# A change to a kernel

A Trainium2 kernel in Tile. Each change is traced through the code before it is run; then its result is given, and at the end why.

## The inputs

From the reference program:

~~~python
D_MODEL = 1024
BATCH = 1
SEQ = 512
DEPTH = 1
CHUNK = 64
Q_BLOCK = 128
N_MEM = 256
HEAD_DIM = 64
A_HEADS = 4
A_QK_DIM = HEAD_DIM
A_V_DIM = 2 * HEAD_DIM
B_HEADS = 8
B_DIM = HEAD_DIM
B_LEFT_CHUNKS = 8
B_BAND = B_LEFT_CHUNKS + 1
REL_CLIP = 128
C_HEADS = 4
C_DIM = 128
D_FF = 2816
ROPE_THETA = 10000.0
EPS = 1e-6
NEG = -1e30
N_BRANCH = 3
A_Q = A_HEADS * 2 * A_QK_DIM
A_V = A_HEADS * A_V_DIM
B_W = B_HEADS * B_DIM
C_W = C_HEADS * C_DIM
BRANCH_W = 512
IN_COLS = 2 * A_Q + A_V + 3 * B_W + C_W
kernel_name = "hybrid_streaming_diff_chunk_mem_layer"
_first_inputs = setup_inputs
_narrow_inputs = setup_inputs
~~~

The reference program's inputs, by name, type and shape:

~~~text
x: float32 [1, 512, 1024]
mem: float32 [1, 256, 1024]
ffn1_norm: float32 [1, 1024]
ffn1_wg: float32 [1, 1024, 2816]
ffn1_wu: float32 [1, 1024, 2816]
ffn1_wd: float32 [1, 2816, 1024]
mix_norm: float32 [1, 1024]
w_in: float32 [1, 1024, 3584]
a_q_norm: float32 [1, 64]
a_k_norm: float32 [1, 64]
a_lambda: float32 [1, 4, 64]
a_sub_norm: float32 [1, 128]
b_q_norm: float32 [1, 64]
b_k_norm: float32 [1, 64]
b_rel_bias: float32 [1, 8, 257]
mem_norm: float32 [1, 1024]
w_mem_kv: float32 [1, 1024, 1024]
c_q_norm: float32 [1, 128]
c_k_norm: float32 [1, 128]
w_gate: float32 [1, 1024, 3072]
b_gate: float32 [1, 3072]
w_branch: float32 [1, 3, 512, 1024]
w_out: float32 [1, 1024, 1024]
ffn2_norm: float32 [1, 1024]
ffn2_wg: float32 [1, 1024, 2816]
ffn2_wu: float32 [1, 1024, 2816]
ffn2_wd: float32 [1, 2816, 1024]
final_norm: float32 [1, 1024]
~~~

## The kernel

This version passes the check below.

~~~python
import math
from contextlib import ExitStack
import numpy as np
import concourse.bass as bass
import concourse.tile as tile
from concourse import mybir
from concourse.masks import make_identity
from concourse._compat import with_exitstack
F32 = mybir.dt.float32
F32R = mybir.dt.float32r
AF = mybir.ActivationFunctionType
ALU = mybir.AluOpType
AX = mybir.AxisListType
PSUM = bass.MemoryType.PSUM
P = 128
D = 1024
S = 512
NT = S // P
ND = D // P
DFF = 2816
NF = DFF // P
NM = 256
NMT = NM // P
EPS = 1e-6
NEG = -1e30
AHEAD = 600
LAMBDA_INIT = 0.8 - 0.6 * math.exp(-0.3 * 0)
C_SCALE = 128 ** -0.5
@with_exitstack
def layer_kernel(ctx: ExitStack, tc: tile.TileContext, a: dict, out: bass.AP):
    nc = tc.nc
    base = ctx.enter_context(tc.tile_pool(name="base", bufs=1))
    pp = ctx.enter_context(tc.tile_pool(name="pp", bufs=1, space=PSUM, reuse_waits="tile"))
    BANKS = {"s": 2, "g": 2, "p": 1, "o": 1, "t": 2}
    def f32(ap):
        return ap.bitcast(F32)
    def bank(tag):
        return pp.tile([P, 512], F32, tag=tag, name="ps_" + tag, bufs=BANKS[tag])
    turn = [0]
    def pair():
        tags = (("s", "s"), ("g", "g"), ("p", "o"))[turn[0] % 3]
        turn[0] += 1
        return [bank(t) for t in tags]
    def buf4k(name):
        return base.tile([P, 1024], F32, tag="raw", name=name, bufs=5)
    def split(raw, hi, lo):
        nc.scalar.copy(out=hi, in_=raw)
        nc.vector.tensor_tensor(out=lo, in0=raw, in1=f32(hi), op=ALU.subtract)
    norm_pool = [None]
    def scratch(name):
        pool, tag, bufs = norm_pool[0]
        return pool.tile([P, 1024], F32, tag=tag, name=name, bufs=bufs)
    def load(src, n):
        raw = buf4k("wraw")[:, :n]
        dst = raw
        if len(src.shape) == 3:
            dst = raw.rearrange("p (a b) -> p a b", a=src.shape[1])
        nc.sync.dma_start(out=dst, in_=src)
        return raw
    def weight(src, n, pool=None, tags=("whi", "wlo"), bufs=4):
        raw = load(src, n)
        hi, lo = ((pool or base).tile([P, 1024], F32R, tag=t, name=t, bufs=bufs)[:, :n] for t in tags)
        split(raw, hi, lo)
        return hi, lo
    def mm3(ps, st, mv, first, last):
        nc.tensor.matmul(ps, lhsT=st[0], rhs=mv[0], start=first, stop=False)
        nc.tensor.matmul(ps, lhsT=st[0], rhs=mv[1], start=False, stop=False)
        return nc.tensor.matmul(ps, lhsT=st[1], rhs=mv[0], start=False, stop=last)
    def tiny(name, n=8, bufs=4):
        return base.tile([P, 8], F32, tag="y_" + name, name=name, bufs=bufs)[:, :n]
    def rsqrt(ms, who=""):
        n = ms.shape[-1]
        rs = tiny("rs" + who, n)
        nc.gpsimd.tensor_tensor(out=rs, in0=ms, in1=mhalf[:, :n], op=ALU.pow)
        return rs
    def rsqrt_mean(ss, n, inv, who):
        ms = tiny("ms" + who, n)
        nc.vector.tensor_scalar(out=ms, in0=ss, scalar1=inv, scalar2=EPS, op0=ALU.mult, op1=ALU.add)
        return rsqrt(ms, who)
    def load_gain(name):
        g = scratch("gain")
        nc.sync.dma_start(out=g, in_=a[name].partition_broadcast(P))
        return g
    def square_half(src, dump, ss):
        nc.scalar.activation(out=dump, in_=src, func=AF.Square, scale=1.0 / 32.0, accum_out=ss)
    def norm_half(xn, src, rs, gain, dh):
        d = slice(dh * 512, dh * 512 + 512)
        nc.vector.scalar_tensor_tensor(out=xn[:, d], in0=src[:, d], scalar=rs, in1=gain[:, d],
                                       op0=ALU.mult, op1=ALU.mult)
    def transpose_half(xn, hh, hl, t, dh):
        ps = bank("t")
        for k in range(4):
            c = (dh * 4 + k) * P
            nc.tensor.transpose(ps[:, k * P:(k + 1) * P], xn[:, c:c + P], ident)
        cols = slice(t * P, (t + 1) * P)
        split(ps.rearrange("p (k t) -> p k t", k=4), hh[:, dh * 4:dh * 4 + 4, cols], hl[:, dh * 4:dh * 4 + 4, cols])
    def norm_T(src, ss, gain, h, t):
        ms = tiny("ms", 1)
        nc.vector.tensor_scalar(out=ms, in0=ss[:, 0:1], scalar1=EPS, scalar2=ss[:, 1:2], op0=ALU.add, op1=ALU.add)
        rs = rsqrt(ms)
        xn = scratch("xn")
        for dh in range(2):
            norm_half(xn, src, rs, gain, dh)
            transpose_half(xn, h[0], h[1], t, dh)
    def rows_T(src, gain, h, t):
        ss = tiny("ss", 2)
        dump = scratch("sq")
        for dh in range(2):
            d = slice(dh * 512, dh * 512 + 512)
            square_half(src[:, d], dump[:, d], ss[:, dh:dh + 1])
        norm_T(src, ss, gain, h, t)
    def new_hT():
        hh = base.tile([P, ND, S], F32R, tag="hh", name="hh")
        hl = base.tile([P, ND, S], F32R, tag="hl", name="hl")
        return hh, hl
    memp = tc.tile_pool(name="memp", bufs=1, reuse_waits="tile")
    mem_pool = memp.__enter__()
    norm_pool[0] = (mem_pool, "norm", 3)
    x_dram = nc.dram_tensor("x_mid", (S, D), F32, kind="Internal").ap()
    x_sb = base.tile([P, NT, D], F32, tag="xy", name="x_sb")
    x_v = a["x"].rearrange("(t p) d -> p t d", p=P)
    for t in range(NT):
        nc.sync.dma_start(out=x_sb[:, t, :], in_=x_v[:, t, :])
        if t == 0:
            gain1 = load_gain("ffn1_norm")
    ident = base.tile([P, P], F32, name="ident")
    make_identity(nc, ident)
    identr = base.tile([P, P], F32R, name="identr")
    nc.vector.tensor_copy(out=identr, in_=ident)
    mhalf = base.tile([P, 8], F32, name="mhalf")
    nc.vector.memset(mhalf, -0.5)
    def add_product(x_sb, stat, nk, w, scale, after=None, rest_tags=None):
        chunks = [(k, min(2, nk - k)) for k in range(0, nk, 2)]
        ntail = 3
        sss = {}
        for dh in range(2):
            d = slice(dh * 512, dh * 512 + 512)
            acc = pair() + pair()
            def chunk(c, *where):
                k0, n = c
                src = w[k0 * P:(k0 + n) * P, d].rearrange("(k p) d -> p k d", p=P)
                return weight(src, n * 512, *where)
            def mms(t, c, wc):
                k0, n = c
                for k in range(n):
                    mm3(acc[t], stat(k0 + k, t), (wc[0][:, k * 512:k * 512 + 512], wc[1][:, k * 512:k * 512 + 512]),
                        k0 + k == 0, k0 + k == nk - 1)
            for c in chunks[:-ntail]:
                wc = chunk(c)
                for t in range(NT):
                    mms(t, c, wc)
            where = [(base, rest_tags, 2)] * 2 + [()] if rest_tags else [()] * ntail
            rest = [(c, chunk(c, *wh)) for c, wh in zip(chunks[-ntail:], where)]
            for t in range(NT):
                for c, wc in rest:
                    mms(t, c, wc)
                nc.vector.scalar_tensor_tensor(out=x_sb[:, t, d], in0=acc[t], scalar=scale, in1=x_sb[:, t, d],
                                               op0=ALU.mult, op1=ALU.add)
                if after:
                    if dh == 0:
                        sss[t] = tiny("sst", 2)
                    square_half(x_sb[:, t, d], acc[t], sss[t][:, dh:dh + 1])
                    if dh == 1:
                        after(t, sss[t])
    def ffn(pre, x_sb, h, after, between=None):
        w1 = a[pre + "_w1"]
        wd = a[pre + "_wd"]
        hh, hl = h
        nf = NF // 2
        with tc.tile_pool(name=pre, bufs=1, reuse_waits="tile") as fp:
            for half in range(2):
                f0 = half * nf
                gt = []
                def up_mm(ps, w, c0, c1):
                    for k in range(ND):
                        o = slice(k * P, (k + 1) * P)
                        mm3(ps[:, c0:c1], (w[0][:, o], w[1][:, o]), (hh[:, k, c0:c1], hl[:, k, c0:c1]),
                            k == 0, k == ND - 1)
                def finish(ps_g, ps_u):
                    sg = fp.tile([P, S], F32, tag="sg", name="sg", bufs=2)
                    nc.scalar.activation(out=sg, in_=ps_g, func=AF.Silu)
                    pr = fp.tile([P, S], F32, tag="pr", name="pr", bufs=2)
                    nc.vector.tensor_tensor(out=pr, in0=sg, in1=ps_u, op=ALU.mult)
                    gh = fp.tile([P, S], F32R, tag="gh", name="gh", bufs=nf)
                    gl = fp.tile([P, S], F32R, tag="gl", name="gl", bufs=nf)
                    split(pr, gh, gl)
                    gt.append((gh, gl))
                ft = 0
                while ft < nf:
                    group = 2 if half == 0 and ft == 0 else 1
                    ws, pss = [], []
                    for i in range(group):
                        ws.append([weight(w1[f0 + ft + i, j], 1024) for j in range(2)])
                        pss.append(pair())
                    for c0, c1 in [(0, 256), (256, 512)] if group == 2 else [(0, 512)]:
                        for i in range(group):
                            for j in range(2):
                                up_mm(pss[i][j], ws[i][j], c0, c1)
                    for i in range(group):
                        finish(*pss[i])
                    ft += group
                def stat(k, t):
                    return tuple(g[:, t * P:(t + 1) * P] for g in gt[k])
                add_product(x_sb, stat, nf, wd[f0 * P:(f0 + nf) * P, :], 0.5, after if half else None)
                if half == 0 and between:
                    between()
    mT = [mem_pool.tile([P, ND, NM], F32R, name=n) for n in ("mh", "ml")]
    def mem_rows():
        gain = load_gain("mem_norm")
        for t in range(NMT):
            mt = scratch("mt")
            nc.sync.dma_start(out=mt, in_=a["mem"][t * P:(t + 1) * P, :])
            rows_T(mt, gain, mT, t)
    h1 = new_hT()
    for t in range(NT):
        rows_T(x_sb[:, t, :], gain1, h1, t)
    mix_in = {}
    def row_mix(t, ss):
        if t == 0:
            mix_in["g"] = load_gain("mix_norm")
            mix_in["h"] = new_hT()
        norm_T(x_sb[:, t, :], ss, mix_in["g"], mix_in["h"], t)
        nc.sync.dma_start(out=x_dram[t * P:(t + 1) * P, :], in_=x_sb[:, t, :])
    ffn("ffn1", x_sb, h1, row_mix, between=mem_rows)
    h2 = mix_in["h"]
    def heads(ap, n):
        return ap.rearrange("p (h d) -> p h d", h=n)
    def rows_product(acc, actT, w, c0, **where):
        for c in range(4):
            wc = weight(w[c * 256:(c + 1) * 256, c0:c0 + 512].rearrange("(k p) n -> p k n", p=P), 1024, **where)
            for t, ps in enumerate(acc):
                for j in range(2):
                    k, o = 2 * c + j, slice(j * 512, j * 512 + 512)
                    mm3(ps, tuple(m[:, k, t * P:(t + 1) * P] for m in actT), (wc[0][:, o], wc[1][:, o]),
                        k == 0, k == ND - 1)
        return acc
    def head_norm(src, dst, sq):
        nh, hd = src.shape[1], src.shape[2]
        nc.scalar.activation(out=sq, in_=src, func=AF.Square)
        ss = tiny("hss", nh)
        nc.vector.tensor_reduce(out=ss, in_=sq, axis=AX.X, op=ALU.add)
        rs = rsqrt_mean(ss, nh, 1.0 / hd, "h")
        nc.vector.tensor_tensor(out=dst, in0=src, in1=rs.unsqueeze(2).broadcast_to([P, nh, hd]), op=ALU.mult)
    def norm4(ps, yn, sq, gain):
        head_norm(heads(ps, 4), heads(yn, 4), heads(sq, 4))
        v = heads(yn, 4)
        nc.vector.tensor_tensor(out=v, in0=v, in1=gain.unsqueeze(1).broadcast_to([P, 4, 128]), op=ALU.mult)
        return yn
    def split_heads(ps, dst, cols):
        for h in range(4):
            split(ps[:, h * P:(h + 1) * P], dst[h][0][:, cols], dst[h][1][:, cols])
    def heads_T(yn, dst, cols):
        ps = bank("t")
        for h in range(4):
            nc.tensor.transpose(ps[:, h * P:(h + 1) * P], yn[:, h * P:(h + 1) * P], ident)
        split_heads(ps, dst, cols)
    mem_w = dict(pool=mem_pool, tags=("mwh", "mwl"), bufs=2)
    gck = mem_pool.tile([P, P], F32, name="gck")
    nc.sync.dma_start(out=gck, in_=a["c_k_norm"].partition_broadcast(P))
    mkT = [base.tile([P, 4, NM], F32R, tag="w4", name=n, bufs=2) for n in ("mkh", "mkl")]
    mk_ps = rows_product([bank("s") for _ in range(NMT)], mT, a["w_mem_kv"], 0, **mem_w)
    for t in range(NMT):
        yn = mem_pool.tile([P, 512], F32, tag="mk", name="mk", bufs=3)
        sq = mem_pool.tile([P, 512], F32, tag="mk", name="mksq", bufs=3)
        heads_T(norm4(mk_ps[t], yn, sq, gck), [(mkT[0][:, h, :], mkT[1][:, h, :]) for h in range(4)],
                slice(t * P, (t + 1) * P))
    cq_ps = rows_product([bank(t) for t in ("g", "g", "p", "o")], h2, a["w_in"], 3072)
    mv_ps = rows_product([bank("s") for _ in range(NMT)], mT, a["w_mem_kv"], 512, **mem_w)
    mv = base.tile([P, NMT, 512], F32, tag="kx", name="mv", bufs=2)
    for t in range(NMT):
        nc.scalar.copy(out=mv[:, t, :], in_=mv_ps[t])
    memp.__exit__(None, None, None)
    norm_pool[0] = (base, "raw", 5)
    y_sb = base.tile([P, ND, S], F32, tag="xy", name="y_sb")
    mix = tc.tile_pool(name="mix", bufs=1, reuse_waits="tile")
    mp = mix.__enter__()
    def bcast(name, src, n):
        g = mp.tile([P, n], F32, name=name)
        nc.sync.dma_start(out=g, in_=src.partition_broadcast(P))
        return g
    gcq = bcast("gcq", a["c_q_norm"], 128)
    gsub = bcast("gsub", a["a_sub_norm"], 128)
    nc.vector.tensor_scalar(out=gsub, in0=gsub, scalar1=1.0 - LAMBDA_INIT, scalar2=None, op0=ALU.mult)
    gb = mp.tile([P, 2, 64], F32, name="gb")
    ga = mp.tile([P, 2, 64], F32, name="ga")
    for g, pre in ((ga, "a"), (gb, "b")):
        nc.sync.dma_start(out=g[:, 0, :], in_=a[pre + "_q_norm"].partition_broadcast(P))
        nc.sync.dma_start(out=g[:, 1, :], in_=a[pre + "_k_norm"].partition_broadcast(P))
        nc.vector.tensor_scalar(out=g[:, 0, :], in0=g[:, 0, :], scalar1=0.125, scalar2=None, op0=ALU.mult)
    cg = mp.tile([P, NT, 2, 64], F32, name="cg")
    sg = mp.tile([P, NT, 2, 64], F32, name="sg")
    rope = a["rope"].rearrange("(t p) c j -> p t c j", p=P)
    for c in range(2):
        nc.sync.dma_start(out=cg[:, :, c, :], in_=rope[:, :, 0, :])
        nc.sync.dma_start(out=sg[:, :, c, :], in_=rope[:, :, 1, :])
        nc.gpsimd.tensor_tensor(out=cg[:, :, c, :], in0=cg[:, :, c, :],
                                in1=ga[:, c, :].unsqueeze(1).broadcast_to([P, NT, 64]), op=ALU.mult)
        for hf in range(2):
            o, i = slice(hf * 32, hf * 32 + 32), slice(32 - hf * 32, 64 - hf * 32)
            nc.gpsimd.tensor_tensor(out=sg[:, :, c, o], in0=sg[:, :, c, o],
                                    in1=ga[:, c, i].unsqueeze(1).broadcast_to([P, NT, 32]), op=ALU.mult)
    la = mp.tile([P, 2, 2, 64], F32, tag="y2", name="la", bufs=2)
    nc.sync.dma_start(out=la, in_=a["a_lambda"].rearrange("(u v) d -> u v d", u=2).partition_broadcast(P))
    lp = mp.tile([P, 2, 64], F32, tag="yb", name="lp", bufs=1)
    nc.vector.tensor_tensor(out=lp, in0=la[:, :, 0, :], in1=la[:, :, 1, :], op=ALU.mult)
    le = mp.tile([P, 4], F32, name="le")
    nc.vector.tensor_reduce(out=le[:, 0:2], in_=lp, axis=AX.X, op=ALU.add)
    nc.scalar.activation(out=le[:, 0:2], in_=le[:, 0:2], func=AF.Exp)
    nlam = le[:, 2:3]
    nc.vector.tensor_scalar(out=nlam, in0=le[:, 1:2], scalar1=-LAMBDA_INIT, scalar2=le[:, 0:1],
                            op0=ALU.add, op1=ALU.subtract)
    hb = mp.tile([P, 24], F32, name="hb")
    with nc.allow_non_contiguous_dma(reason="3072 words, once"):
        nc.sync.dma_start(out=hb, in_=a["b_gate"].rearrange("(n p) -> p n", p=P))
    nc.vector.tensor_scalar(out=hb, in0=hb, scalar1=0.5, scalar2=None, op0=ALU.mult)
    def p_tile(name):
        return mp.tile([P, 512], F32, tag="p", name=name, bufs=4)
    def pT_tile(name):
        return mp.tile([P, 512], F32, tag="pT", name=name, bufs=2)
    def proj_rows(ps, chunks, t, n):
        cols = slice(t * P, (t + 1) * P)
        for k in range(ND):
            w = chunks[k // 2]
            o = slice((k % 2) * n, (k % 2) * n + n)
            mm3(ps[:, :n], (h2[0][:, k, cols], h2[1][:, k, cols]), (w[0][:, o], w[1][:, o]), k == 0, k == ND - 1)
            yield
    def new_oT(name):
        return (mp.tile([P, S], F32R, tag="oh", name=name + "h", bufs=9),
                mp.tile([P, S], F32R, tag="ol", name=name + "l", bufs=9))
    def p_transposed(pt, n):
        ps = bank("t")
        for j in range(n):
            nc.tensor.transpose(ps[:, j * P:(j + 1) * P], pt[:, j * P:(j + 1) * P], ident)
        pT = pT_tile("pT")
        nc.scalar.copy(out=pT[:, :n * P], in_=ps[:, :n * P])
        return pT
    class MemStep:
        cq = [new_oT("cq") for _ in range(4)]
        def __init__(self, i):
            self.i = i
            self.qs = slice(i * P, (i + 1) * P)
        def proj(self):
            yn = mp.tile([P, 512], F32, tag="fh" if self.i < 2 else "fl", name="yn", bufs=2)
            sq = mp.tile([P, 512], F32, tag="gt", name="sq", bufs=2)
            self.yn = norm4(cq_ps[self.i], yn, sq, gcq)
        def qt(self):
            heads_T(self.yn, self.cq, self.qs)
        def sc(self):
            qs = self.qs
            self.sum = tiny("sum", 4)
            self.pts = []
            for hp in range(2):
                s_ps = bank("s")
                sv = heads(s_ps, 2)
                for j in range(2):
                    h = 2 * hp + j
                    mm3(sv[:, j, :], tuple(v[:, qs] for v in self.cq[h]), (mkT[0][:, h, :], mkT[1][:, h, :]), True, True)
                nm = tiny("nm", 2)
                nc.vector.tensor_reduce(out=nm, in_=sv, axis=AX.X, op=ALU.max, negate=True)
                nc.vector.tensor_scalar(out=nm, in0=nm, scalar1=C_SCALE, scalar2=None, op0=ALU.mult)
                pt = p_tile("p")
                for j in range(2):
                    h = 2 * hp + j
                    nc.scalar.activation(out=heads(pt, 2)[:, j, :], in_=sv[:, j, :], func=AF.Exp, scale=C_SCALE,
                                         bias=nm[:, j:j + 1], accum_out=self.sum[:, h:h + 1])
                self.pts.append(pt)
        def pt(self):
            self.pT = [p_transposed(pt, 4) for pt in self.pts]
        def pv(self):
            self.o = bank("g")
            for hp, pT in enumerate(self.pT):
                for j in range(4):
                    h, m = 2 * hp + j // NMT, j % NMT
                    hs = slice(h * P, (h + 1) * P)
                    nc.tensor.matmul(self.o[:, hs], lhsT=pT[:, j * P:(j + 1) * P], rhs=mv[:, m, hs],
                                     start=m == 0, stop=m == NMT - 1)
            nc.vector.reciprocal(out=self.sum, in_=self.sum)
            self.ot_sb = mp.tile([P, 512], F32, tag="fl", name="ot", bufs=2)
            nc.vector.tensor_tensor(out=heads(self.ot_sb, 4), in0=heads(self.o, 4),
                                    in1=self.sum.unsqueeze(2).broadcast_to([P, 4, P]), op=ALU.mult)
        def ot(self):
            ps = bank("t")
            for h in range(4):
                nc.tensor.transpose(ps[:, h * P:(h + 1) * P], self.ot_sb[:, h * P:(h + 1) * P], ident)
            split_heads(ps, oc, self.qs)
    class Unit:
        def __init__(self, u, oT):
            self.u, self.isa, self.oT = u, u < 4, oT
            self.ws = None
        def start(self):
            self.ws = [weight(a["w_u"][self.u, c], 768) for c in range(4)]
            self.qk = mp.tile([P, 4, S], F32R, tag="qk", name="qk", bufs=2)
            self.kx = base.tile([P, 2, S], F32R, tag="kx", name="kx", bufs=2)
            self.v = mp.tile([P, NT, P], F32, tag="vt", name="vt", bufs=2)
            if not self.isa:
                self.wb = base.tile([P, 2, 512], F32, tag="w4", name="wb", bufs=2)
                for c in range(2):
                    nc.sync.dma_start(out=self.wb[:, c, :], in_=a["relb"][(self.u - 4) * 2 + c])
                nc.gpsimd.memset(self.wb[0:64, :, 448:512], NEG)
    class UnitStep:
        def __init__(self, unit, i):
            self.un, self.i = unit, i
            self.qs = slice(i * P, (i + 1) * P)
        def proj(self):
            un, t = self.un, self.i
            if t == 0:
                un.start()
            ps = bank("p")
            yield from proj_rows(ps, un.ws, t, 384)
            with tc.high_priority(offset=AHEAD):
                x = heads(ps[:, 0:256], 4)
                sq = mp.tile([P, 4, 64], F32, tag="squ", name="squ", bufs=1)
                nc.scalar.activation(out=sq, in_=x, func=AF.Square)
                nc.scalar.copy(out=un.v[:, t, :], in_=ps[:, 256:384])
                ss = tiny("hss", 4)
                nc.vector.tensor_reduce(out=ss, in_=sq, axis=AX.X, op=ALU.add)
                rs = rsqrt_mean(ss, 4, 1.0 / 64, "h")
                y2 = mp.tile([P, 4, 64], F32, tag="y2", name="y2", bufs=2)
                xq, y2q = (v.rearrange("p (g c) d -> p g c d", g=2) for v in (x, y2))
                def rep(tab):
                    return tab.unsqueeze(2).broadcast_to([P, 2, 2, tab.shape[-1]])
                if un.isa:
                    yb = mp.tile([P, 4, 64], F32, tag="yb", name="yb", bufs=1)
                    ybq = yb.rearrange("p (g c) d -> p g c d", g=2)
                    for hf in range(2):
                        o, i = slice(hf * 32, hf * 32 + 32), slice(32 - hf * 32, 64 - hf * 32)
                        nc.vector.tensor_tensor(out=ybq[:, :, :, o], in0=xq[:, :, :, i], in1=rep(sg[:, t, :, o]),
                                                op=ALU.mult)
                    nc.vector.tensor_tensor(out=y2q, in0=xq, in1=rep(cg[:, t, :, :]), op=ALU.mult)
                    nc.vector.tensor_tensor(out=y2, in0=y2, in1=yb, op=ALU.add)
                else:
                    nc.vector.tensor_tensor(out=y2q, in0=xq, in1=rep(gb), op=ALU.mult)
                nc.vector.tensor_tensor(out=y2, in0=y2, in1=rs.unsqueeze(2).broadcast_to([P, 4, 64]), op=ALU.mult)
                hl = mp.tile([P, 4, 3, 64], F32R, tag="hl3", name="hl3", bufs=2)
                nc.scalar.copy(out=hl[:, :, 0, :], in_=y2)
                nc.vector.tensor_tensor(out=hl[:, :, 1, :], in0=y2, in1=f32(hl[:, :, 0, :]), op=ALU.subtract)
                nc.scalar.copy(out=hl[:, 2:4, 2, :], in_=y2[:, 2:4, :])
            self.hl = hl
        def qt(self):
            un, hl, qs = self.un, self.hl, self.qs
            p1 = bank("t")
            for c in range(4):
                nc.tensor.transpose(p1[:, c * P:(c + 1) * P].bitcast(F32R),
                                    hl[:, c, 0:2, :].rearrange("p a b -> p (a b)"), identr)
            nc.scalar.copy(out=un.qk[:, :, qs], in_=heads(p1, 4))
            p2 = bank("t")
            for c in range(2):
                nc.tensor.transpose(p2[:, c * P:(c + 1) * P].bitcast(F32R),
                                    hl[:, 2 + c, 1:3, :].rearrange("p a b -> p (a b)"), identr)
            nc.vector.tensor_copy(out=un.kx[:, :, qs], in_=heads(p2[:, 0:256], 2))
        def sc(self):
            un, i, qs = self.un, self.i, self.qs
            nk = (i + 1) * P
            self.pts = []
            self.sum = tiny("sum", 2)
            for c in range(2):
                s_ps = bank("s")
                q = un.qk[:, c, qs]
                for j, k in enumerate((un.qk[:, 2 + c, :nk], un.kx[:, c, :nk])):
                    out_ = s_ps[:, :nk]
                    if i == 0:
                        k, out_ = k.unsqueeze(1).broadcast_to([P, 2, P]), heads(s_ps[:, :256], 2)
                    nc.tensor.matmul(out_, lhsT=q, rhs=k, start=j == 0, stop=j == 1)
                pt = p_tile("p")[:, :nk]
                self.pts.append(pt)
                nm = tiny("nm", 1)
                src = s_ps[:, :nk]
                if un.isa:
                    nc.vector.memset(s_ps[0:64, nk - 64:nk], NEG)
                else:
                    nc.vector.tensor_tensor(out=pt, in0=src, in1=un.wb[:, c, 512 - nk:512], op=ALU.add)
                    src = pt
                nc.vector.tensor_reduce(out=nm, in_=src, axis=AX.X, op=ALU.max, negate=True)
                nc.scalar.activation(out=pt, in_=src, func=AF.Exp, bias=nm, accum_out=self.sum[:, c:c + 1])
            self.rr = tiny("rr", 2)
            nc.vector.reciprocal(out=self.rr, in_=self.sum)
            if un.isa:
                cf = tiny("cf", 1)
                nc.vector.tensor_scalar(out=cf, in0=self.rr[:, 1:2], scalar1=self.sum[:, 0:1], scalar2=nlam,
                                        op0=ALU.mult, op1=ALU.mult)
                p0, p1 = self.pts
                nc.vector.scalar_tensor_tensor(out=p0, in0=p1, scalar=cf, in1=p0, op0=ALU.mult, op1=ALU.add)
                self.pts = [p0]
        def pt(self):
            self.pT = [p_transposed(pt, self.i + 1) for pt in self.pts]
        def pv(self):
            un, i = self.un, self.i
            self.o = o = bank("o")
            for c, pT in enumerate(self.pT):
                vs = slice(0, 128) if un.isa else slice(c * 64, c * 64 + 64)
                for j in range(i + 1):
                    nc.tensor.matmul(o[:, vs], lhsT=pT[:, j * P:(j + 1) * P], rhs=un.v[:, j, vs],
                                     start=j == 0, stop=j == i)
            self.ot_sb = ot = mp.tile([P, P], F32, tag="ot", name="ot", bufs=2)
            o, rr = o[:, 0:P], self.rr
            if un.isa:
                ss = tiny("oss", 1)
                nc.scalar.activation(out=ot, in_=o, func=AF.Square, scale=rr[:, 0:1], accum_out=ss)
                rs = rsqrt_mean(ss, 1, 1.0 / P, "o")
                nc.vector.tensor_tensor(out=rs, in0=rs, in1=rr[:, 0:1], op=ALU.mult)
                nc.vector.scalar_tensor_tensor(out=ot, in0=o, scalar=rs, in1=gsub, op0=ALU.mult, op1=ALU.mult)
            else:
                nc.vector.tensor_tensor(out=heads(ot, 2), in0=heads(o, 2),
                                        in1=rr.unsqueeze(2).broadcast_to([P, 2, 64]), op=ALU.mult)
        def ot(self):
            un = self.un
            ps = self.o[:, P:2 * P]
            nc.tensor.transpose(ps, self.ot_sb, ident)
            split(ps, un.oT[0][:, self.qs], un.oT[1][:, self.qs])
    def gate_pieces(n, oT, done=None):
        for d in range(ND):
            g_ps = bank("g")
            for piece in range(2):
                raw = load(a["w_gb"][n, d, piece], 768)
                hi = mp.tile([P, 768], F32R, tag="fh", name="fh", bufs=2)
                lo = mp.tile([P, 768], F32R, tag="fl", name="fl", bufs=2)
                split(raw, hi, lo)
                for j in range(6):
                    k = piece * 6 + j
                    w = (hi[:, j * P:(j + 1) * P], lo[:, j * P:(j + 1) * P])
                    if k < ND:
                        mm3(g_ps, w, (h2[0][:, k, :], h2[1][:, k, :]), k == 0, k == ND - 1)
                        if k == ND - 1:
                            gt = mp.tile([P, S], F32, tag="gt", name="gt", bufs=2)
                            nc.scalar.activation(out=gt, in_=g_ps, func=AF.Tanh, scale=0.5,
                                                 bias=hb[:, n * ND + d:n * ND + d + 1])
                            b_ps = bank("g")
                    else:
                        k -= ND
                        mm3(b_ps, w, oT[k], k == 0, k == 3)
                    if j < 5:
                        yield
                if piece:
                    y = y_sb[:, d, :]
                    if n == 2:
                        nc.vector.scalar_tensor_tensor(out=y, in0=gt, scalar=1.0, in1=b_ps, op0=ALU.add, op1=ALU.mult)
                    else:
                        nc.vector.scalar_tensor_tensor(out=gt, in0=gt, scalar=1.0, in1=b_ps, op0=ALU.add, op1=ALU.mult)
                        nc.gpsimd.tensor_tensor(out=y, in0=y, in1=gt, op=ALU.add)
                    if done:
                        done(d)
                yield
    def advance(gen, n):
        for _ in range(n):
            next(gen, None)
    oc = [new_oT("oc") for _ in range(4)]
    nxt = {"qt": "sc", "sc": "pt", "pt": "pv", "pv": "ot"}
    todo = {(kind, stage): [] for kind in "cu" for stage in ("qt", "sc", "pt", "pv", "ot")}
    def due(kind, stage, most=NT):
        steps = todo[kind, stage][:most]
        del todo[kind, stage][:most]
        for st in steps:
            with tc.high_priority(offset=AHEAD):
                getattr(st, stage)()
            if stage in nxt:
                todo[kind, nxt[stage]].append(st)
    def born(kind, step):
        todo[kind, "qt"].append(step)
    def run_both(step):
        pr = step.proj()
        advance(pr, 2)
        due("u", "ot")
        due("c", "ot")
        advance(pr, 1)
        due("c", "sc", most=1)
        advance(pr, 1)
        due("u", "pt")
        advance(pr, 2)
        due("u", "qt")
        advance(pr, 3)
        due("c", "qt", most=2)
        due("u", "pv")
        due("u", "sc")
        due("c", "pt")
        due("c", "pv")
        born("u", step)
    def run(step, fill):
        pr = step.proj() if step else iter(())
        if not step:
            pr, fill = fill, fill
        advance(pr, 2)
        due("u", "ot")
        due("c", "ot")
        due("c", "sc")
        advance(pr, 2)
        due("u", "pt")
        advance(pr, 2)
        due("u", "qt")
        advance(pr, 3 if step else 2)
        due("c", "pt")
        advance(fill, 1)
        due("u", "sc")
        advance(fill, 1)
        due("u", "pv")
        due("c", "pv")
        advance(fill, 4)
        if step:
            born("u", step)
    yT = []
    def y_done(d):
        if d % 4 == 0 and d:
            yT.extend(zip(*[[v[:, j, :] for j in range(4)] for v in
                            [mp.tile([P, 4, S], F32R, tag="qk", name=n, bufs=2) for n in ("yh", "yl")]]))
        elif d < 4:
            yT.append(new_oT("y"))
        yh, yl = yT[d]
        nc.scalar.mul(out=yh, in_=y_sb[:, d, :], mul=0.5)
        nc.vector.scalar_tensor_tensor(out=yl, in0=y_sb[:, d, :], scalar=0.5, in1=f32(yh),
                                       op0=ALU.mult, op1=ALU.subtract)
    def fillers():
        yield from gate_pieces(2, oc)
        yield from gate_pieces(0, oa)
        yield from gate_pieces(1, ob, y_done)
    oa, ob = [], []
    fill = fillers()
    with tc.manual_schedule(engines={mybir.EngineType.PE}):
        for i in range(NT):
            step = MemStep(i)
            step.proj()
            born("c", step)
        for u in range(8):
            o = oa if u < 4 else ob
            o.append(new_oT("o"))
            un = Unit(u, o[u % 4])
            for i in range(NT):
                if u == 0:
                    run_both(UnitStep(un, i))
                else:
                    run(UnitStep(un, i), fill)
        for _ in range(3):
            run(None, fill)
        for _ in fill:
            pass
    x_sb = base.tile([P, NT, D], F32, tag="xy", name="x_sb")
    for t in range(NT):
        nc.sync.dma_start(out=x_sb[:, t, :], in_=x_dram[t * P:(t + 1) * P, :])
    ffn_in = {}
    def row_ffn(t, ss):
        if t == 0:
            ffn_in["g"] = load_gain("ffn2_norm")
            ffn_in["h"] = new_hT()
        norm_T(x_sb[:, t, :], ss, ffn_in["g"], ffn_in["h"], t)
    add_product(x_sb, lambda k, t: tuple(v[:, t * P:(t + 1) * P] for v in yT[k]), ND, a["w_out"], 1.0,
                row_ffn, rest_tags=("kx", "w4"))
    mix.__exit__(None, None, None)
    gf = []
    def row_out(t, ss):
        if t == 0:
            gf.append(load_gain("final_norm"))
        ms = tiny("ms", 1)
        nc.vector.tensor_scalar(out=ms, in0=ss[:, 0:1], scalar1=EPS, scalar2=ss[:, 1:2], op0=ALU.add, op1=ALU.add)
        rs = rsqrt(ms)
        xn = scratch("xn")
        for dh in range(2):
            d = slice(dh * 512, dh * 512 + 512)
            norm_half(xn, x_sb[:, t, :], rs, gf[0], dh)
            nc.sync.dma_start(out=out[t * P:(t + 1) * P, d], in_=xn[:, d])
    ffn("ffn2", x_sb, ffn_in["h"], row_out)
def _rope_table():
    half = 32
    inv = np.float32(10000.0) ** (-np.arange(half, dtype=np.float32) / np.float32(half))
    ang = np.arange(S, dtype=np.float32)[:, None] * inv.astype(np.float32)[None, :]
    c, s = np.cos(ang).astype(np.float32), np.sin(ang).astype(np.float32)
    return np.ascontiguousarray(np.stack([np.concatenate([c, c], 1), np.concatenate([-s, s], 1)], 1))
def _layout(inputs):
    f = {k: np.asarray(v) for k, v in inputs.items()}
    c = np.ascontiguousarray
    r = {"x": c(f["x"][0]), "mem": c(f["mem"][0]), "rope": _rope_table()}
    for k in ("ffn1_norm", "mix_norm", "a_q_norm", "a_k_norm", "a_lambda", "a_sub_norm", "b_q_norm", "b_k_norm",
              "mem_norm", "w_mem_kv", "c_q_norm", "c_k_norm", "b_gate", "w_out", "ffn2_norm", "final_norm", "w_in",
              "ffn1_wd", "ffn2_wd"):
        r[k] = c(f[k][0])
    for pre in ("ffn1", "ffn2"):
        w = np.stack([f[pre + "_wg"][0], f[pre + "_wu"][0]])
        w = w.reshape(2, ND, P, NF, P).transpose(3, 0, 2, 1, 4)
        r[pre + "_w1"] = c(w).reshape(NF, 2, P, ND * P)
    w = f["w_in"][0][:, :3072].reshape(4, 2, P, 2, 3, 4, P)
    w = w.transpose(3, 5, 0, 2, 1, 4, 6)
    r["w_u"] = c(w).reshape(8, 4, P, 768)
    w = f["w_gate"][0].reshape(ND, P, 3, ND, P).transpose(2, 3, 1, 0, 4)
    b = f["w_branch"][0].reshape(3, 4, P, ND, P).transpose(0, 3, 2, 1, 4)
    w = np.concatenate([w, b], axis=3).reshape(3, ND, P, 2, 768)
    r["w_gb"] = c(w.transpose(0, 1, 3, 2, 4))
    idx = np.minimum(np.arange(P)[:, None] - np.arange(512)[None, :] + 384, 128) + 128
    r["relb"] = c(f["b_rel_bias"][0][:, idx])
    return r
def kernel(**inputs):
    import concourse.bacc as bacc
    from concourse.bass_utils import run_bass_kernel_spmd
    nc = bacc.Bacc("TRN2", target_bir_lowering=False, num_devices=1, dynamic_dma_scratch_size=1024)
    arrays, aps = {}, {}
    for name, v in _layout(inputs).items():
        arrays[f"in_{name}"] = v
        aps[name] = nc.dram_tensor(f"in_{name}", v.shape, mybir.dt.from_np(v.dtype), kind="ExternalInput").ap()
    out = nc.dram_tensor("out", (S, D), F32, kind="ExternalOutput").ap()
    with tile.TileContext(nc, schedule_with_timeline_sim=True) as tc:
        layer_kernel(tc, aps, out)
    r = run_bass_kernel_spmd(nc, [arrays], core_ids=[0])
    return r.results[0]["out"].reshape(1, S, D)
~~~

## The check

Each version is built for the chip and then run in the instruction-level simulator with its race detector on. The run must end, and the outputs must be finite and agree with the reference within bounds. A version can fail by a data race, a semaphore race, a deadlock, NaN or inf, wrong values, a read of memory that it has not written, or a refusal by the build. The simulator fills memory that was never written with NaN and refuses most reads of bytes that still belong to an earlier tile. Tile gives a tile its slot at its first write; tiles of one tag take their slots in the order in which the code first writes them, while other ready work may be reordered; a deadlock over slots is found when the kernel is built.

## Change 1, to the kernel above

~~~diff
--- before.py
+++ after.py
@@ -246,14 +246,11 @@
         v = heads(yn, 4)
         nc.vector.tensor_tensor(out=v, in0=v, in1=gain.unsqueeze(1).broadcast_to([P, 4, 128]), op=ALU.mult)
         return yn
-    def split_heads(ps, dst, cols):
-        for h in range(4):
-            split(ps[:, h * P:(h + 1) * P], dst[h][0][:, cols], dst[h][1][:, cols])
     def heads_T(yn, dst, cols):
         ps = bank("t")
         for h in range(4):
             nc.tensor.transpose(ps[:, h * P:(h + 1) * P], yn[:, h * P:(h + 1) * P], ident)
-        split_heads(ps, dst, cols)
+        split(heads(ps, 4), dst[0][:, :, cols], dst[1][:, :, cols])
     mem_w = dict(pool=mem_pool, tags=("mwh", "mwl"), bufs=2)
     gck = mem_pool.tile([P, P], F32, name="gck")
     nc.sync.dma_start(out=gck, in_=a["c_k_norm"].partition_broadcast(P))
@@ -262,9 +259,8 @@
     for t in range(NMT):
         yn = mem_pool.tile([P, 512], F32, tag="mk", name="mk", bufs=3)
         sq = mem_pool.tile([P, 512], F32, tag="mk", name="mksq", bufs=3)
-        heads_T(norm4(mk_ps[t], yn, sq, gck), [(mkT[0][:, h, :], mkT[1][:, h, :]) for h in range(4)],
-                slice(t * P, (t + 1) * P))
-    cq_ps = rows_product([bank(t) for t in ("g", "g", "p", "o")], h2, a["w_in"], 3072)
+        heads_T(norm4(mk_ps[t], yn, sq, gck), mkT, slice(t * P, (t + 1) * P))
+    cq_ps = rows_product([bank(t) for t in ("p", "o", "g", "g")], h2, a["w_in"], 3072)
     mv_ps = rows_product([bank("s") for _ in range(NMT)], mT, a["w_mem_kv"], 512, **mem_w)
     mv = base.tile([P, NMT, 512], F32, tag="kx", name="mv", bufs=2)
     for t in range(NMT):
@@ -301,7 +297,7 @@
                                     in1=ga[:, c, i].unsqueeze(1).broadcast_to([P, NT, 32]), op=ALU.mult)
     la = mp.tile([P, 2, 2, 64], F32, tag="y2", name="la", bufs=2)
     nc.sync.dma_start(out=la, in_=a["a_lambda"].rearrange("(u v) d -> u v d", u=2).partition_broadcast(P))
-    lp = mp.tile([P, 2, 64], F32, tag="yb", name="lp", bufs=1)
+    lp = mp.tile([P, 2, 64], F32, tag="yb", name="lp", bufs=2)
     nc.vector.tensor_tensor(out=lp, in0=la[:, :, 0, :], in1=la[:, :, 1, :], op=ALU.mult)
     le = mp.tile([P, 4], F32, name="le")
     nc.vector.tensor_reduce(out=le[:, 0:2], in_=lp, axis=AX.X, op=ALU.add)
@@ -325,8 +321,8 @@
             mm3(ps[:, :n], (h2[0][:, k, cols], h2[1][:, k, cols]), (w[0][:, o], w[1][:, o]), k == 0, k == ND - 1)
             yield
     def new_oT(name):
-        return (mp.tile([P, S], F32R, tag="oh", name=name + "h", bufs=9),
-                mp.tile([P, S], F32R, tag="ol", name=name + "l", bufs=9))
+        return (mp.tile([P, 4, S], F32R, tag="oh", name=name + "h", bufs=2),
+                mp.tile([P, 4, S], F32R, tag="ol", name=name + "l", bufs=2))
     def p_transposed(pt, n):
         ps = bank("t")
         for j in range(n):
@@ -335,7 +331,7 @@
         nc.scalar.copy(out=pT[:, :n * P], in_=ps[:, :n * P])
         return pT
     class MemStep:
-        cq = [new_oT("cq") for _ in range(4)]
+        cq = new_oT("cq")
         def __init__(self, i):
             self.i = i
             self.qs = slice(i * P, (i + 1) * P)
@@ -354,7 +350,7 @@
                 sv = heads(s_ps, 2)
                 for j in range(2):
                     h = 2 * hp + j
-                    mm3(sv[:, j, :], tuple(v[:, qs] for v in self.cq[h]), (mkT[0][:, h, :], mkT[1][:, h, :]), True, True)
+                    mm3(sv[:, j, :], tuple(v[:, h, qs] for v in self.cq), (mkT[0][:, h, :], mkT[1][:, h, :]), True, True)
                 nm = tiny("nm", 2)
                 nc.vector.tensor_reduce(out=nm, in_=sv, axis=AX.X, op=ALU.max, negate=True)
                 nc.vector.tensor_scalar(out=nm, in0=nm, scalar1=C_SCALE, scalar2=None, op0=ALU.mult)
@@ -382,7 +378,7 @@
             ps = bank("t")
             for h in range(4):
                 nc.tensor.transpose(ps[:, h * P:(h + 1) * P], self.ot_sb[:, h * P:(h + 1) * P], ident)
-            split_heads(ps, oc, self.qs)
+            split(heads(ps, 4), oc[0][:, :, self.qs], oc[1][:, :, self.qs])
     class Unit:
         def __init__(self, u, oT):
             self.u, self.isa, self.oT = u, u < 4, oT
@@ -409,7 +405,7 @@
             yield from proj_rows(ps, un.ws, t, 384)
             with tc.high_priority(offset=AHEAD):
                 x = heads(ps[:, 0:256], 4)
-                sq = mp.tile([P, 4, 64], F32, tag="squ", name="squ", bufs=1)
+                sq = mp.tile([P, 4, 64], F32, tag="squ", name="squ", bufs=2)
                 nc.scalar.activation(out=sq, in_=x, func=AF.Square)
                 nc.scalar.copy(out=un.v[:, t, :], in_=ps[:, 256:384])
                 ss = tiny("hss", 4)
@@ -420,7 +416,7 @@
                 def rep(tab):
                     return tab.unsqueeze(2).broadcast_to([P, 2, 2, tab.shape[-1]])
                 if un.isa:
-                    yb = mp.tile([P, 4, 64], F32, tag="yb", name="yb", bufs=1)
+                    yb = mp.tile([P, 4, 64], F32, tag="yb", name="yb", bufs=2)
                     ybq = yb.rearrange("p (g c) d -> p g c d", g=2)
                     for hf in range(2):
                         o, i = slice(hf * 32, hf * 32 + 32), slice(32 - hf * 32, 64 - hf * 32)
@@ -491,7 +487,7 @@
                 for j in range(i + 1):
                     nc.tensor.matmul(o[:, vs], lhsT=pT[:, j * P:(j + 1) * P], rhs=un.v[:, j, vs],
                                      start=j == 0, stop=j == i)
-            self.ot_sb = ot = mp.tile([P, P], F32, tag="ot", name="ot", bufs=2)
+            self.ot_sb = ot = mp.tile([P, P], F32, tag="ot", name="ot", bufs=3)
             o, rr = o[:, 0:P], self.rr
             if un.isa:
                 ss = tiny("oss", 1)
@@ -506,7 +502,7 @@
             un = self.un
             ps = self.o[:, P:2 * P]
             nc.tensor.transpose(ps, self.ot_sb, ident)
-            split(ps, un.oT[0][:, self.qs], un.oT[1][:, self.qs])
+            split(ps, *(v[:, un.u % 4, self.qs] for v in un.oT))
     def gate_pieces(n, oT, done=None):
         for d in range(ND):
             g_ps = bank("g")
@@ -527,7 +523,7 @@
                             b_ps = bank("g")
                     else:
                         k -= ND
-                        mm3(b_ps, w, oT[k], k == 0, k == 3)
+                        mm3(b_ps, w, tuple(v[:, k, :] for v in oT), k == 0, k == 3)
                     if j < 5:
                         yield
                 if piece:
@@ -543,7 +539,7 @@
     def advance(gen, n):
         for _ in range(n):
             next(gen, None)
-    oc = [new_oT("oc") for _ in range(4)]
+    oc = new_oT("oc")
     nxt = {"qt": "sc", "sc": "pt", "pt": "pv", "pv": "ot"}
     todo = {(kind, stage): [] for kind in "cu" for stage in ("qt", "sc", "pt", "pv", "ot")}
     def due(kind, stage, most=NT):
@@ -559,51 +555,47 @@
     def run_both(step):
         pr = step.proj()
         advance(pr, 2)
-        due("u", "ot")
         due("c", "ot")
         advance(pr, 1)
+        due("c", "pt")
         due("c", "sc", most=1)
         advance(pr, 1)
+        due("u", "ot")
         due("u", "pt")
         advance(pr, 2)
         due("u", "qt")
+        due("c", "qt")
         advance(pr, 3)
-        due("c", "qt", most=2)
+        due("c", "pv")
         due("u", "pv")
         due("u", "sc")
-        due("c", "pt")
-        due("c", "pv")
         born("u", step)
-    def run(step, fill):
-        pr = step.proj() if step else iter(())
-        if not step:
-            pr, fill = fill, fill
+    def run(step, fill, n):
+        pr = step.proj() if step else fill
         advance(pr, 2)
         due("u", "ot")
         due("c", "ot")
-        due("c", "sc")
         advance(pr, 2)
         due("u", "pt")
-        advance(pr, 2)
+        due("c", "pt")
+        advance(pr, 2 if step else 1)
         due("u", "qt")
-        advance(pr, 3 if step else 2)
-        due("c", "pt")
+        advance(pr, 3 if step else 0)
+        due("c", "pv")
         advance(fill, 1)
         due("u", "sc")
         advance(fill, 1)
         due("u", "pv")
-        due("c", "pv")
-        advance(fill, 4)
+        advance(fill, n - 2)
         if step:
             born("u", step)
     yT = []
     def y_done(d):
-        if d % 4 == 0 and d:
-            yT.extend(zip(*[[v[:, j, :] for j in range(4)] for v in
-                            [mp.tile([P, 4, S], F32R, tag="qk", name=n, bufs=2) for n in ("yh", "yl")]]))
-        elif d < 4:
+        if d == 0:
             yT.append(new_oT("y"))
-        yh, yl = yT[d]
+        if d == 4:
+            yT.append([mp.tile([P, 4, S], F32R, tag="qk", name=n, bufs=2) for n in ("yh", "yl")])
+        yh, yl = (v[:, d % 4, :] for v in yT[d // 4])
         nc.scalar.mul(out=yh, in_=y_sb[:, d, :], mul=0.5)
         nc.vector.scalar_tensor_tensor(out=yl, in0=y_sb[:, d, :], scalar=0.5, in1=f32(yh),
                                        op0=ALU.mult, op1=ALU.subtract)
@@ -611,24 +603,25 @@
         yield from gate_pieces(2, oc)
         yield from gate_pieces(0, oa)
         yield from gate_pieces(1, ob, y_done)
-    oa, ob = [], []
-    fill = fillers()
     with tc.manual_schedule(engines={mybir.EngineType.PE}):
         for i in range(NT):
             step = MemStep(i)
             step.proj()
             born("c", step)
+        due("c", "qt", most=2)
+        oa = new_oT("oa")
+        fill = fillers()
         for u in range(8):
-            o = oa if u < 4 else ob
-            o.append(new_oT("o"))
-            un = Unit(u, o[u % 4])
+            if u == 4:
+                ob = new_oT("ob")
+            un = Unit(u, oa if u < 4 else ob)
             for i in range(NT):
                 if u == 0:
                     run_both(UnitStep(un, i))
                 else:
-                    run(UnitStep(un, i), fill)
+                    run(UnitStep(un, i), fill, 7 if u < 4 else 6)
         for _ in range(3):
-            run(None, fill)
+            run(None, fill, 2)
         for _ in fill:
             pass
     x_sb = base.tile([P, NT, D], F32, tag="xy", name="x_sb")
@@ -640,7 +633,7 @@
             ffn_in["g"] = load_gain("ffn2_norm")
             ffn_in["h"] = new_hT()
         norm_T(x_sb[:, t, :], ss, ffn_in["g"], ffn_in["h"], t)
-    add_product(x_sb, lambda k, t: tuple(v[:, t * P:(t + 1) * P] for v in yT[k]), ND, a["w_out"], 1.0,
+    add_product(x_sb, lambda k, t: tuple(v[:, k % 4, t * P:(t + 1) * P] for v in yT[k // 4]), ND, a["w_out"], 1.0,
                 row_ffn, rest_tags=("kx", "w4"))
     mix.__exit__(None, None, None)
     gf = []
~~~

### Trace

1. Hunks in order.
- `split_heads` is removed; `heads_T` and `MemStep.ot` do one `split` over four heads.
- `heads_T` for memory keys takes `mkT` itself.
- `cq_ps` banks go from g,g,p,o to p,o,g,g.
- `yb` and `squ` go to bufs 2 and `ot` to 3.
- `oh`/`ol` become two slots of [P,4,S] each instead of nine of [P,S].
- `cq`, `oc`, `oa`, `ob` and y are now four-head tiles, with indices adapted.
- `run_both`/`run` reorder stages and the fill counts become 7, 6 and 2.
- `oa` and `ob` are made later; two `qt` stages run ahead of unit 0.
- `yT` holds two pairs, indexed `d // 4`, `k // 4`.

2. Operands and names. `split(heads(ps, 4), dst[0][:, :, cols], ...)` has [P,4,128] on every side; `mkT` is [P,4,NM] and `cq`, `oc` are [P,4,S]. Partitions stay in dim 0. The subtract has one PSUM input (`raw`) and one SBUF input (`f32(hi)`), within the Trainium skill's limit of one PSUM tensor input for VectorE (PSUM — Partial Sum Buffer). Matmul slices such as `v[:, h, qs]` are 2-D. No call of `split_heads` remains. `fillers` reads `oa` and `ob` only when it reaches them; step 8 counts that.

3. Space. `oh` plus `ol`: 2·9·2048 = 36864 bytes before, 2·2·8192 = 32768 after. Additions: 1024 (`yb`) + 1024 (`squ`) + 512 (`ot`) = 2560. The pool shrinks by 1536 bytes. `lp` also says bufs 2, so tag `yb` is consistent.

4. Trips of `run_both`. Before unit 0, `due("c","qt",most=2)` runs qt 0 and 1, leaving c sc=[0,1], qt=[2,3].
- i=0: c sc(0); then c qt(2), qt(3).
- i=1: c pt(0), c sc(1), u qt(0), c pv(0), u sc(0).
- i=2: c ot(0), c pt(1), c sc(2), u pt(0), u qt(1), c pv(1), u pv(0), u sc(1).
- i=3: c ot(1), c pt(2), c sc(3), u ot(0), u pt(1), u qt(2), c pv(2), u pv(1), u sc(2).
Each has 2+1+1+2+3 = 9 advances, enough for 8 yields and the tail of `proj`.

5. Tag `pT` has 2 slots. At i=2, c pt(1) takes both and u pt(0) wants a third before c pv(1) frees one. PE is held to code order, so does it lock? The ACT copy of u pt(0) waits, holding one of two `t` banks. PE then reaches u qt(1): p1 takes the other `t` bank, is copied to `un.qk` and released; p2 takes that same bank, since slots come from a free pool. It is copied to `un.kx`. Projection matmuls follow, then c pv(1) reads both older pT tiles and frees them. The held copy then runs before u pv(0). At i=3 it is the same. One blocked bank never becomes two here, so PE keeps moving.

6. Unit 1, i=0 reverses it: u pt(2) takes one pT, then c pt(3) needs two. c3a gets the second slot; c3b waits and holds one `t` bank. u qt(3) uses the other bank twice. Next comes c pv(3), before u pv(2). It needs c3b, which has no slot yet. The loop `for hp, pT in enumerate(self.pT)` finishes all four matmuls on c3a first; these are its last readers, so its slot is released, c3b is copied, and the second four proceed. The wait is satisfied by PE work already issued. For u ≥ 4 two pT tiles appear per step, but no c stages remain.

7. `oh`/`ol` order of first write: cq, oc (c ot(0), i=2), oa (u ot(0), i=3), ob, y. cq takes one slot and oc the other. oa needs cq free: its last reader, c sc(3), stands before `due("u", "ot")` at i=3. Were it behind `due("u", "pv")`, the `o` bank would stay full and block u pv; the moved line `due("c", "sc", most=1)` settles that.

8. Fill counts. Each `gate_pieces` has 8·2·6 = 96 yields. Units 1–3 give 12·7 = 84; units 4–7 give 16·6 = 96; total 180.
- oc must be complete before its first read, at next 9 (piece 1, j=2). Unit 1 i=0 stops at 7, and c ot(3) runs early at i=1.
- ob's first write is u4's step 0 ot, at u=4 i=3. oc's last read is next 96, and 84+12 = 96 is reached at u=4 i=1. The slot is free.
- oa's first read is next 105; u3 step 3's ot is at u=4 i=2, after next 96 and before next 97.
- The three trailing runs advance 2+2+1+1+1 = 7 each, to 201. Gate 0 ends at 192; ob's first read is next 201. The last ot comes after next 196, in the third run.
- y's first write is next 204, after oa's last reader.

9. Other tags.
- `p` (4): at i=2, u0 holds one (`self.pts = [p0]`) and c2 takes two; at i=3, u1 and c3 hold three, and u2 follows pt(u1). At unit 1 i=0 both pt stages precede u sc(3).
- `fl` (2): order yn2, yn3, ot0 to ot3, then gate `lo`. ot0 follows qt(2); ot3 follows c ot(1). The first gate `lo` uses ot2's slot; the second, at next 7, reuses it after piece 0's matmuls while ot3 lives on.
- `kx` (2): mv, u0, u1. u1's kx is first written at qt in unit 1 i=1, after pv(3), mv's last reader.
- `sum` (4): u1's sum is fifth, after pv(0); c3's is sixth, after pv(1).
- `g`: pv(3) precedes the first gate bank.
- `o`: u ot still precedes the next u pv in every trip.

10. y tiles. d=0 appends the `oh` pair and d=4 the `qk` pair, so `yT[d // 4]` exists for each d. The `qk` slots need u6 and u7 released; u7's last sc is in the first trailing run, well before d=4. `add_product` indexes k 0..7 alike. The values keep their formulas. `cq_ps[i]` still holds query block i, only in another bank.

11. Weighing: no fault was followed to a failure. The riskiest access is the c3b write to `pT` inside the chain of step 6, closed by `for hp, pT in enumerate(self.pT)`, whose first four matmuls free the slot. Next is oa's reuse of cq's slot, closed by the position of `due("c", "sc", most=1)`. Both are tight, and a slot deadlock in the build is the main remaining risk; the forecast is that the version passes.

Verdict before the run: it passes the check (chance of passing: 86 in 100).

### Result

The version passed the check.

## Why change 1 passed

A near version read memory that it had not written, or went out of bounds:

~~~text
RuntimeError: Attempt to read data for sbuf tensor oah_3108 (id: 444) accessed memory that's potentially conflicting with
  - cqh_3044 (line 324, id: 420)
~~~

From that version to this one:

~~~diff
--- before.py
+++ after.py
@@ -579,7 +579,7 @@
         due("u", "pt")
         due("c", "pt")
-        advance(pr, 2)
+        advance(pr, 2 if step else 1)
         due("u", "qt")
-        advance(pr, 3 if step else 2)
+        advance(pr, 3 if step else 0)
         due("c", "pv")
         advance(fill, 1)
@@ -611,10 +611,8 @@
         due("c", "qt", most=2)
         oa = new_oT("oa")
+        fill = fillers()
         for u in range(8):
-            if u == 1:
-                fill = gate_pieces(2, oc)
             if u == 4:
                 ob = new_oT("ob")
-                fill = gate_pieces(0, oa)
             un = Unit(u, oa if u < 4 else ob)
             for i in range(NT):
@@ -622,6 +620,5 @@
                     run_both(UnitStep(un, i))
                 else:
-                    run(UnitStep(un, i), fill, 8 if u < 4 else 6)
-        fill = gate_pieces(1, ob, y_done)
+                    run(UnitStep(un, i), fill, 7 if u < 4 else 6)
         for _ in range(3):
             run(None, fill, 2)
~~~

The deciding place is the gate's read of `oa`: `mm3(b_ps, w, tuple(v[:, k, :] for v in oT), k == 0, k == 3)` takes all 512 columns of a head, so all four query blocks must be written first. The last block is unit 3's step 3: `qt` and `sc` at u=4 i=0, `pt` and `pv` at i=1, `ot` at i=2.

In the passing version one `fill = fillers()` chains the gates. Units 1 to 3 take 12·7 = 84 of gate 2's 96 yields, so u=4 i=0 and i=1 spend its last 12. Gate 0 starts at next 97, after that `ot`, and head 3 is read at its twelfth next, 108, in i=3.

The near version spent 12·8 = 96 before u=4 and began `gate_pieces(0, oa)` there. Its twelfth next then falls at the end of i=1, one trip before the `ot`. The message reports a read of `oah_3108` over bytes of `cqh_3044`, the earlier tile in that `oh` slot. The exact columns are not named; unit 3's last block is likely. The deciding rule comes from the code's trip order, and the message shows the refusal.

Gate 1 needed the same care. With 7 yields per trailing run, `ob` is first read at next 201, after the last `ot` at 196. The near version's tail took 10 per run and would reach head 3 in the second run, before that `ot`; not run.

On a chip. No chip run of this version is shown, and a pass in the simulator leaves that open.

The trace in hindsight. The forecast was right. Step 8 decided it: it counted 84 + 96 = 180, put unit 3's last `ot` "after next 96 and before next 97", and the first reads at 105 for `oa` and 201 for `ob`. These recount correctly, and the near version's failure sits on exactly that margin. Step 11, however, ranked the `pT` chain and the reuse of cq's slot as riskiest, above this count. Recounted: the counts of the steps hold, but step 7 misnames the line that moved. `due("c", "sc", most=1)` is unchanged context in the diff; `due("u", "ot")` was moved below it. The order that step 7 gives, c sc(3) before u ot(0) at i=3, is right. The pass settles the open doubt of a slot deadlock in the build, over `pT` and over `oa` reusing cq's slot.

To carry over. When per-head tiles are merged and a filler generator is paced by fixed counts against a staged pipeline, count the yields up to the first read of each head and compare that with the trip of the last stage that writes its last block.
